# A change to a kernel

A Trainium2 kernel in Tile for eight cores. Each change is traced through the code before it is run; then its result is given, and at the end why.

## The inputs

From the reference program:

~~~python
D_MODEL = 1024
BATCH = 1
SEQ = 2048
DEPTH = 1
PLE_DIM = 256
RWKV_HEADS = 8
RWKV_HEAD_DIM = 64
RWKV_WIDTH = RWKV_HEADS * RWKV_HEAD_DIM
DECAY_LORA = 64
AAA_LORA = 64
MV_LORA = 32
GATE_LORA = 128
LNX_EPS = 64e-5
SWA_Q_HEADS = 8
SWA_KV_HEADS = 2
SWA_HEAD_DIM = 64
SWA_GROUP = SWA_Q_HEADS // SWA_KV_HEADS
SWA_WIDTH = SWA_Q_HEADS * SWA_HEAD_DIM
SWA_KV_WIDTH = SWA_KV_HEADS * SWA_HEAD_DIM
WINDOW = 128
BLOCK = 128
ATTN_SCALE = 1.0 / math.sqrt(SWA_HEAD_DIM)
REL_BUCKETS = 32
REL_MAX_DIST = 128
MIX_WIDTH = RWKV_WIDTH + SWA_WIDTH
D_FF = 4 * D_MODEL
NORM_EPS = 1e-6
RWKV_COLS = 3 * RWKV_WIDTH + DECAY_LORA + AAA_LORA + GATE_LORA
SWA_COLS = SWA_WIDTH + 2 * SWA_KV_WIDTH
IN_COLS = RWKV_COLS + SWA_COLS
kernel_name = "hymba_rwkv7_swa_sink_hybrid"
_drawn_inputs = setup_float32
def setup_float32(seed: int = 0) -> dict:
    key = jax.random.key(0)
    ks = iter(jax.random.split(key, 40))
    f32 = jnp.float32
    def nrm(shape, scale):
        return jax.random.normal(next(ks), shape, f32) * scale
    def gain(shape):
        return 1.0 + nrm(shape, 0.05)
    L, Lm1 = DEPTH, DEPTH - 1
    return {
        "x": nrm((BATCH, SEQ, D_MODEL), 1.0),
        "p": nrm((DEPTH, BATCH, SEQ, PLE_DIM), 1.0),
        "norm_mix_g": gain((L, D_MODEL)),
        "w_in": nrm((L, D_MODEL, IN_COLS), D_MODEL ** -0.5),
        "mu_shift": jax.random.uniform(next(ks), (L, RWKV_COLS), f32),
        "w0": jax.random.uniform(next(ks), (L, RWKV_WIDTH), f32, -5.0, 0.0),
        "w_up": nrm((L, DECAY_LORA, RWKV_WIDTH), 0.1),
        "a0": nrm((L, RWKV_WIDTH), 0.1),
        "a_up": nrm((L, AAA_LORA, RWKV_WIDTH), 0.5 * AAA_LORA ** -0.5),
        "g_up": nrm((L, GATE_LORA, RWKV_WIDTH), GATE_LORA ** -0.5),
        "vres_down": nrm((Lm1, D_MODEL, MV_LORA), D_MODEL ** -0.5),
        "mu_vres": jax.random.uniform(next(ks), (Lm1, MV_LORA), f32),
        "v0": 1.0 + nrm((Lm1, RWKV_WIDTH), 0.1),
        "vres_up": nrm((Lm1, MV_LORA, RWKV_WIDTH), 0.5 * MV_LORA ** -0.5),
        "k_k": 0.85 + nrm((L, RWKV_WIDTH), 0.05),
        "k_a": 1.0 + nrm((L, RWKV_WIDTH), 0.05),
        "r_k": nrm((L, RWKV_HEADS, RWKV_HEAD_DIM), 0.1),
        "lnx_g": gain((L, RWKV_WIDTH)),
        "lnx_b": nrm((L, RWKV_WIDTH), 0.01),
        "sinks": nrm((L, SWA_Q_HEADS), 1.0),
        "rel_bias": nrm((REL_BUCKETS, SWA_Q_HEADS), 0.5),
        "w_out": nrm((L, MIX_WIDTH, D_MODEL), MIX_WIDTH ** -0.5),
        "norm_mlp_g": gain((L, D_MODEL)),
        "w_ff_up": nrm((L, D_MODEL, D_FF), D_MODEL ** -0.5),
        "w_ff_down": nrm((L, D_FF, D_MODEL), D_FF ** -0.5),
        "ple_proj": nrm((L, PLE_DIM, D_MODEL), PLE_DIM ** -0.5),
        "ple_norm_g": gain((L, D_MODEL)),
        "ple_gate": nrm((L, D_MODEL, D_MODEL), D_MODEL ** -0.5),
        "final_norm_g": gain((D_MODEL,)),
    }
def setup_float32(seed=0):
    import zlib
    import numpy as np
    out = dict(_drawn_inputs(seed))
    spreads = {}
    factors = {'w_up': 3.183,
     'a0': 3.799,
     'k_k': 14.715,
     'k_a': 2.73,
     'lnx_g': 3.455,
     'lnx_b': 30.276,
     'sinks': 8.0,
     'ple_norm_g': 3.36,
     'rel_bias': 3.228}
    for name, (base, spread) in spreads.items():
        noise = np.random.default_rng([zlib.crc32(name.encode()), seed]).standard_normal(out[name].shape)
        drawn = base * np.exp(spread * noise) if base else spread * noise
        out[name] = __import__('jax').numpy.asarray(drawn.astype(out[name].dtype))
    for name, factor in factors.items():
        out[name] = (out[name] * factor).astype(out[name].dtype)
    return out
def setup_inputs():
    return {k: jnp.asarray(v).astype(jnp.bfloat16) for k, v in setup_float32(0).items()}
~~~

## The kernel

This version passes the check below. Parts that the changes do not touch are left out, as marked.

~~~python
import math
from contextlib import ExitStack
import ml_dtypes
import numpy as np
import concourse.bass as bass
from concourse import mybir
F32 = mybir.dt.float32
BF = mybir.dt.bfloat16
ACT = mybir.ActivationFunctionType
OP = mybir.AluOpType
AX = mybir.AxisListType
GROUPS = [list(range(8))]
DBG = None
NEG = -1.0e30
NEWTON = 2
def input_shard_spec():
    return {}
def _constants():
    i = np.arange(128)
    same64 = (i[:, None] // 64) == (i[None, :] // 64)
    same16 = (i[:, None] // 16) == (i[None, :] // 16)
    ident = np.eye(128)
# ... lines 23 to 29 left out
    scan = np.tile((np.arange(256) % 64 != 0) * 1.0, (128, 1))
# ... lines 31 to 45 left out
def kernel(tc, ins, outs):
# ... lines 47 to 51 left out
    wd = nc.dram_tensor("relvec", [8, 768], BF, kind="Internal")
    pid = nc.sync.partition_id()
    V, S, G, PE = nc.vector, nc.scalar, nc.gpsimd, nc.tensor
    def dbg(name, ap):
        if DBG is not None:
            d = nc.dram_tensor("dbg_" + name, list(ap.shape), ap.dtype, kind="Internal")
            nc.sync.dma_start(out=d[tuple(slice(None) for _ in ap.shape)], in_=ap)
            DBG.append("dbg_" + name)
# ... lines 60 to 64 left out
    ):
        pools = {}
        def bank(name="b", dt=F32, tag=None):
            tag, bufs = pools[tag or pools["tag"]]
            return pools["pool"].tile([128, 512] if dt == F32 else [128, 1024], dt, name=name, tag=tag, bufs=bufs)
        def use(tag):
            pools["tag"] = tag
        rwx = ExitStack()
        rp = rwx.enter_context(tc.sbuf_pool(name="rw", bufs=1))
        pools["pool"] = pp
        pools.update(prep=("prep", 3), sol=("sol", 3), swa=("swa", 2))
# ... lines 76 to 78 left out
        xin = kp.tile([128, 2, 1024], BF, name="xin")
        W = rp.tile([128, 2, 4, 4, 128], BF, name="W")
        BK = rp.tile([128, 4, 4, 2, 64], BF, name="BK")
        AR = rp.tile([128, 4, 4, 2, 64], BF, name="AR")
        xh = W[:, 0, 0:2].rearrange("p a c t -> p (a c t)")
        xd = ins["x"][0]
        cb = kp.tile([128, 1280], BF, name="cb")
        ident, center, ones = cb[:, 0:128], cb[:, 128:256], cb[:, 256:384]
        mmk, ndk, adk, aok, scanm, flip = cb[:, 384:512], cb[:, 512:640], cb[:, 640:768], cb[:, 768:896], cb[:, 896:1152], cb[:, 1152:1280]
        flag = kp.tile([128, 10], F32, name="flag")
        pr = kp.tile([58, 128], BF, name="pr")
        rows = [("norm_mix_g", 8), ("mu_shift", 14), ("w0", 4), ("a0", 4), ("k_k", 4), ("k_a", 4), ("lnx_g", 4), ("lnx_b", 4), ("norm_mlp_g", 8), ("r_k", 4)]
        off = {}
# ... lines 92 to 95 left out
        def row(eng, nm):
            src = ins[nm][0]
            if nm == "r_k":
                src = src.rearrange("h d -> (h d)")
            n = dict(rows)[nm]
            eng.dma_start(out=pr[off[nm] : off[nm] + n, :], in_=src.rearrange("(b p) -> b p", p=128))
        wtiles = [wp.tile([128, 8, 512], BF, name=f"win{i}", tag="w8k") for i in range(5)]
# ... lines 103 to 105 left out
        def load_win(gi):
            c = order[gi]
            t = wtiles[gi // 2][:, :, (gi % 2) * 256 : (gi % 2) * 256 + 256]
            nc.sync.dma_start(out=t, in_=win_d[:, :, c : c + 256])
            for half in range(2):
                wcol[c + 128 * half] = t[:, :, half * 128 : half * 128 + 128]
        lw = rp.tile([128, 2, 512], BF, name="lw")
        V.memset(lw[:], 0.0)
        gup = rp.tile([128, 512], BF, name="gup")
        hot = rp.tile([33, 768], BF, name="hot")
        rb = rp.tile([33, 8], BF, name="rb")
        snk = rp.tile([128, 8], BF, name="snk")
        pin = rp.tile([128, 2, 256], BF, name="pin")
        gple = rp.tile([128, 1024], BF, name="gple")
        gfin = kp.tile([128, 1024], BF, name="gfin")
        wple = rp.tile([128, 2, 1024], BF, name="wple")
# ... lines 122 to 125 left out
        S.dma_start(out=cb[:], in_=big_d[:, :])
# ... lines 127 to 153 left out
        def stream(pool, tag, src, rows_, i, bufs):
            t = pool.tile([128, 8, 512] if not rows_ else [128, 4, 1024], BF, name="wst", tag=tag, bufs=bufs)
            nc.sync.dma_start(out=t[:], in_=src[:, i * 4 : i * 4 + 4, :] if rows_ else src[:, :, i * 512 : i * 512 + 512])
            return t[:]
# ... lines 158 to 163 left out
        prm = kp.tile([128, 58], F32, name="prm")
        pb = bank("prb", BF, tag="sol")
        PE.transpose(pb[:, 0:58], pr[:], ident[0:58, 0:58])
        V.tensor_copy(out=prm[:], in_=pb[:, 0:58])
        nhalf = kp.tile([128, 8], F32, name="nhalf")
        V.memset(nhalf[:], -0.5)
        I32 = mybir.dt.int32
        def rstd(out, in_, eps, scale=1.0):
            n = out.free_size() if hasattr(out, "free_size") else int(np.prod(out.shape[1:]))
            nw = kp.tile([128, 3, 16], F32, name="nw", bufs=3)
            x, y, t = (nw[:, i, 0:n] for i in range(3))
            V.tensor_scalar(out=x, in0=in_, scalar1=eps, scalar2=None, op0=OP.add)
            V.tensor_scalar(out=y.bitcast(I32), in0=x.bitcast(I32), scalar1=1, scalar2=None, op0=OP.logical_shift_right)
            V.tensor_scalar(out=y.bitcast(I32), in0=y.bitcast(I32), scalar1=-1.0, scalar2=float(0x5F3759DF), op0=OP.mult, op1=OP.add)
            for it in range(NEWTON):
                V.scalar_tensor_tensor(out=t, in0=y, scalar=-0.5, in1=y, op0=OP.mult, op1=OP.mult)
                V.tensor_mul(out=t, in0=t, in1=x)
                if it == NEWTON - 1 and scale != 1.0:
                    V.tensor_scalar(out=t, in0=t, scalar1=1.5, scalar2=scale, op0=OP.add, op1=OP.mult)
                    V.tensor_mul(out=out, in0=t, in1=y)
                else:
                    V.scalar_tensor_tensor(out=out if it == NEWTON - 1 else y, in0=t, scalar=1.5, in1=y, op0=OP.add, op1=OP.mult)
        def rstdp(out, in_, eps):
            G.tensor_scalar(out=out, in0=in_, scalar1=eps, scalar2=None, op0=OP.add)
            G.tensor_tensor(out=out, in0=out, in1=nhalf[:, 0 : out.shape[1]], op=OP.pow)
        def par(nm, i):
            return prm[:, off[nm] + i : off[nm] + i + 1]
        prx = kp.tile([128, 40], F32, name="prx")
        o1 = off["mu_shift"]
        V.tensor_scalar(out=prx[:, 0:14], in0=prm[:, o1 : o1 + 14], scalar1=-1.0, scalar2=1.0, op0=OP.mult, op1=OP.add)
        o1 = off["w0"]
        V.tensor_scalar(out=prx[:, 14:22], in0=prm[:, o1 : o1 + 8], scalar1=0.5, scalar2=None, op0=OP.mult)
        o1 = off["k_a"]
        V.tensor_scalar(out=prx[:, 22:26], in0=prm[:, o1 : o1 + 4], scalar1=0.5, scalar2=None, op0=OP.mult)
        V.tensor_scalar(out=prx[:, 26:30], in0=prm[:, o1 : o1 + 4], scalar1=-0.5, scalar2=1.0, op0=OP.mult, op1=OP.add)
        rkm = rp.tile([128, 4, 128], BF, name="rkm")
        for j in range(4):
            V.tensor_scalar(out=rkm[:, j], in0=ones, scalar1=par("r_k", j), scalar2=None, op0=OP.mult)
        if True:
            ss = kp.tile([128, 3], F32, name="ss")
            rs = kp.tile([128, 3], F32, name="rs")
            junk = BK[:, 0:2].rearrange("p a c b t -> p (a c b t)")
            dg = sp.tile([128, 3, 128], BF, name="dg")
# ... lines 207 to 218 left out
            hT = rp.tile([128, 8, 384], BF, name="hT")
# ... lines 220 to 227 left out
            def proj(blk, out):
                b = bank("zb")
                w = wcol[blk * 128]
                for k in range(8):
                    PE.matmul(b[:, 0:257], lhsT=w[:, k], rhs=hT[:, k, 127:384], start=(k == 0), stop=(k == 7))
                m = sp.tile([128, 256], BF, name="zm", bufs=2)
                S.mul(out=m[:], in_=b[:, 0:256], mul=par("mu_shift", blk))
                V.scalar_tensor_tensor(out=out, in0=b[:, 1:257], scalar=prx[:, blk : blk + 1], in1=m[:], op0=OP.mult, op1=OP.add)
            xwa = rp.tile([128, 256], BF, name="xwa")
            xg = rp.tile([128, 256], BF, name="xg")
# ... lines 238 to 242 left out
            vT = rp.tile([128, 4, 256], BF, name="vT")
            Pend = rp.tile([128, 4, 4], F32, name="Pend")
            E = rp.tile([128, 4, 256], BF, name="E")
            Fb = rp.tile([128, 4, 256], BF, name="Fb")
            GT = rp.tile([128, 4, 4, 64], BF, name="GT")
            BKT = rp.tile([128, 4, 4, 128], BF, name="BKT")
            UV = rp.tile([128, 2, 4, 4, 64], BF, name="UV")
            Rf = rp.tile([128, 4, 4, 64], BF, name="Rf")
            idp = rp.tile([128, 4, 4, 64], BF, name="idp")
            Rg = rp.tile([128, 4, 256], BF, name="Rg")
            Z = rp.tile([128, 5, 4, 128], BF, name="Z")
            XK = rp.tile([128, 4, 4, 128], BF, name="XK")
            zero = rp.tile([128, 512], BF, name="zero")
# ... lines 256 to 259 left out
            idr = rp.tile([128, 4, 64], BF, name="idr")
# ... lines 261 to 264 left out
            NDt = [sp.tile([128, 4, 128], BF, name=f"ND{c}") for c in range(4)]
            ABt = [sp.tile([128, 4, 128], BF, name=f"AB{c}") for c in range(4)]
            PPt = [sp.tile([128, 256], BF, name=f"PP{c}") for c in range(2)]
# ... lines 268 to 272 left out
            def ch(ap):
                return ap.rearrange("p (c t) -> p c t", c=4)
            def m4(out, lhsT, rhs, start=True, stop=True):
                for c in range(4):
                    PE.matmul(out[:, c * 128 : c * 128 + 128], lhsT=lhsT[:, c], rhs=rhs[:, c], start=start, stop=stop, skip_group_check=True)
            def v4(b):
                return b[:].rearrange("p (j t) -> p j t", j=4)
            cnt = [0]
            def evict(out, in_):
                cnt[0] += 1
                if cnt[0] % 2:
                    V.tensor_copy(out=out, in_=in_)
                else:
                    S.copy(out=out, in_=in_)
            tags = dict(AD="t1", A4="t1", ET="t1", N2="t3", X0="t3", X3="t3", A2="t4", X1="t4", AO="t6", X2="t6")
            D4t = [sp.tile([128, 4, 128], BF, name=f"D4{c}") for c in range(4)]
            for c in range(4):
                G.memset(D4t[c][:], 0.0)
            def sol(name):
                return sp.tile([128, 4, 128], BF, name=name, tag=tags[name], bufs=4)
# ... lines 293 to 307 left out
            def cstep(j, name, lhsT, rhs, add=None, block=None):
# ... lines 309 to 315 left out
                t = None if block is not None else sp.tile([128, 4, 64], BF, name=name, tag="c" + name, bufs=4)[:]
# ... lines 317 to 326 left out
            def prep_a(j):
                def tt(name, dt=BF):
                    return sp.tile([128, 256], dt, name=name, bufs=2)
# ... lines 330 to 351 left out
                rf = sp.tile([128, 4], F32, name="rnf", bufs=2)
                rnb = sp.tile([128, 4], BF, name="rnb", bufs=2)
# ... lines 354 to 357 left out
                rn2 = sp.tile([128, 4, 64], BF, name="rn2", bufs=2)
# ... lines 359 to 385 left out
            def front(j):
                ND, AB = NDt[j], ABt[j]
# ... lines 388 to 392 left out
                bkp = sp.tile([128, 4, 128], BF, name="bkp", bufs=2)
# ... lines 394 to 400 left out
                D1 = sp.tile([128, 4, 64], BF, name="D1", bufs=4)
# ... lines 402 to 418 left out
                AD, AO = sol("AD")[:], sol("AO")[:]
# ... lines 420 to 422 left out
            def x0(j, m):
                bx = bank("x0_b", tag=("sol", "prep")[j % 2])
                for c in range(4):
                    for h in range(2):
                        q = half[h]
                        PE.matmul(bx[q, c * 128 : c * 128 + 64], lhsT=AR[:, j, c, 0, :], rhs=ident[:, q], start=True, stop=True, skip_group_check=True)
                        PE.matmul(bx[q, c * 128 + 64 : c * 128 + 128], lhsT=W[:, h, j, c, 0:64], rhs=UV[:, h, j, c, :], start=True, stop=True, skip_group_check=True)
                m["X0"] = sol("X0")[:]
                (S.copy if j % 2 else V.tensor_copy)(out=m["X0"], in_=v4(bx))
# ... lines 432 to 462 left out
            wv8 = rp.tile([8, 768], BF, name="wv8")
# ... lines 464 to 468 left out
            biasN = rp.tile([128, 8, 256], BF, name="biasN")
            biasT = rp.tile([128, 2, 8, 128], BF, name="biasT")
# ... lines 471 to 473 left out
            biasP = rp.tile([128, 8, 128], BF, name="biasP")
# ... lines 475 to 477 left out
            for job in ("A0", "A1", "B0", "A2", "F0", "B1", "A3", "F1", "B2", "F2", "B3", "F3"):
# ... lines 479 to 483 left out
                else:
                    ms.append(front(j))
            for nm, lt, rh, add in chain_steps:
                for j in range(4):
# ... lines 488 to 498 left out
            qT = rp.tile([128, 4, 256], BF, name="qT")
            for j in range(4):
                b = bank("q_b", tag="swa")
                w = wcol[1792 + j * 128]
                for k in range(8):
                    PE.matmul(b[:, 0:256], lhsT=w[:, k], rhs=hT[:, k, 128:384], start=(k == 0), stop=(k == 7))
                S.mul(out=qT[:, j], in_=b[:, 0:256], mul=0.125)
            kTT = rp.tile([128, 2, 384], BF, name="kTT")
            wk, wv = wcol[2304], wcol[2432]
            b = bank("k_b", tag="swa")
            for k in range(8):
                PE.matmul(b[:, 0:384], lhsT=wk[:, k], rhs=hT[:, k], start=(k == 0), stop=(k == 7))
            S.copy(out=kTT[:, 0], in_=b[:, 0:384])
            for h in range(2):
                G.dma_start(out=kTT[half[h], 1], in_=kTT[half[1 - h], 0])
            va = rp.tile([128, 3, 2, 66], BF, name="va")
            V.memset(va[:], 1.0)
            b = bank("v_b2", tag="swa")
            for t in range(3):
                for k in range(8):
                    PE.matmul(b[:, t * 128 : t * 128 + 128], lhsT=hT[:, k, t * 128 : t * 128 + 128], rhs=wv[:, k], start=(k == 0), stop=(k == 7))
            S.copy(out=va[:, :, :, 0:64], in_=b[:, 0:384].rearrange("p (t g d) -> p t g d", t=3, g=2))
            jple = rp.tile([128, 512], BF, name="jple")
            pT = rp.tile([128, 2, 256], BF, name="pT")
            b = bank("pT_b", BF, tag="swa")
            for tb in range(2):
                for k in range(2):
                    PE.transpose(b[:, k * 256 + tb * 128 : k * 256 + tb * 128 + 128], pin[:, tb, k * 128 : k * 128 + 128], ident)
            V.tensor_copy(out=pT[:], in_=b[:, 0:512].rearrange("p (k t) -> p k t", k=2))
            ep = kp.tile([128, 2, 1024], BF, name="ep")
            es = kp.tile([128, 2, 2], F32, name="es")
            er = kp.tile([128, 2], F32, name="er")
            for tb in range(2):
                bs = []
                for n in range(2):
                    b = bank("e_b", tag="swa")
                    for k in range(2):
                        PE.matmul(b[:], lhsT=pT[:, k, tb * 128 : tb * 128 + 128], rhs=wple[:, k, n * 512 : n * 512 + 512], start=(k == 0), stop=(k == 1))
                    S.activation(out=jple[:], in_=b[:], func=ACT.Square, scale=1.0 / 32.0, accum_out=es[:, tb, n : n + 1])
                    bs.append(b)
                V.tensor_add(out=er[:, tb : tb + 1], in0=es[:, tb, 0:1], in1=es[:, tb, 1:2])
                rstdp(er[:, tb : tb + 1], er[:, tb : tb + 1], 1e-6)
                G.tensor_scalar(out=er[:, tb : tb + 1], in0=er[:, tb : tb + 1], scalar1=0.5, scalar2=None, op0=OP.mult)
                for n in range(2):
                    V.scalar_tensor_tensor(out=ep[:, tb, n * 512 : n * 512 + 512], in0=bs[n][:], scalar=er[:, tb : tb + 1], in1=gple[:, n * 512 : n * 512 + 512], op0=OP.mult, op1=OP.mult)
            slx.close()
            xp = xpx.enter_context(tc.sbuf_pool(name="xch", bufs=1, side="right", reuse_waits="tile"))
            LZ = xp.tile([128, 4, 4, 64], BF, name="LZ")
            snd = xp.tile([128, 4, 128], BF, name="snd")
            allz = xp.tile([128, 8, 4, 128], BF, name="allz")
            nmx = rp.tile([128, 2, 2, 4], BF, name="nmx")
            nsk = rp.tile([128, 2, 4], BF, name="nsk")
            esk = rp.tile([128, 2, 2, 4], F32, name="esk")
            swT = kp.tile([128, 4, 256], BF, name="swT")
            Sp = xp.tile([128, 8, 4, 64], BF, name="Sp")
            S0 = xp.tile([128, 4, 64], BF, name="S0")
            V.tensor_scalar(out=nsk[:], in0=snk[:].rearrange("p (j h) -> p h j", h=2), scalar1=-1.0, scalar2=None, op0=OP.mult)
            def local_states():
                for c2 in range(2):
                    b = bank("lz_b", tag="sol")
                    for i in range(2):
                        for j in range(4):
                            for h in range(2):
                                q = half[h]
                                col = i * 256 + j * 64
                                PE.matmul(b[q, col : col + 64], lhsT=BKT[:, j, c2 * 2 + i, q], rhs=UV[:, h, j, c2 * 2 + i, :], start=True, stop=True, skip_group_check=True)
                    evict(LZ[:, c2 * 2 : c2 * 2 + 2], b[:].rearrange("p (c j t) -> p c j t", c=2, j=4))
            def chain(c):
                bz = [bank("z_b", tag="sol") for h in range(2)]
                for j in range(4):
                    for h in range(2):
                        q = half[h]
                        if c < 3:
                            PE.matmul(bz[h][q, j * 128 : j * 128 + 128], lhsT=GT[q, j, c, :], rhs=Z[q, c, j, :], start=(j == 0), stop=False, skip_group_check=True)
                        else:
                            PE.matmul(bz[h][q, j * 128 : j * 128 + 64], lhsT=GT[q, j, c, :], rhs=Z[q, c, j, 0:64], start=(j == 0), stop=False, skip_group_check=True)
                            PE.matmul(bz[h][q, j * 128 + 64 : j * 128 + 128], lhsT=Z[q, c, j, 64:128], rhs=GT[q, j, c, :], start=False, stop=False, skip_group_check=True)
                for h in range(2):
                    q = half[h]
                    PE.matmul(bz[h][q, :].rearrange("p (j t) -> p j t", j=4)[:, :, 0:64], lhsT=ident[q, q], rhs=LZ[q, c], start=False, stop=True, skip_group_check=True)
                for h in range(2):
                    q = half[h]
                    dst = snd[q] if c == 3 else Z[q, c + 1]
                    (S.copy if h else V.tensor_copy)(out=dst, in_=bz[h][q, :].rearrange("p (j t) -> p j t", j=4))
            def logits(tb, jj):
                bs = [bank("lg_b", tag="swa") for h in range(2)]
                for h in range(2):
                    hs = slice(h + 4 * jj, h + 4 * jj + 3, 2)
                    b3 = bs[h][:].rearrange("p (j t) -> p j t", j=2)
                    if tb == 0:
                        PE.matmul(b3[:, :, 0:128], lhsT=flip, rhs=biasP[:, hs, :], start=True, stop=False, skip_group_check=True)
                        PE.matmul(b3[:, :, 128:256], lhsT=flip, rhs=biasN[:, hs, 128:256], start=False, stop=False, skip_group_check=True)
                    else:
                        PE.matmul(bs[h][:], lhsT=flip, rhs=biasN[:, hs, :], start=True, stop=False, skip_group_check=True)
                for i in range(2):
                    for h in range(2):
                        q = half[h]
                        j = jj * 2 + i
                        PE.matmul(bs[h][:, i * 256 : i * 256 + 256], lhsT=qT[q, j, tb * 128 : tb * 128 + 128], rhs=kTT[q, (j // 2) ^ h, tb * 128 : tb * 128 + 256], start=False, stop=True, skip_group_check=True)
                for h in range(2):
                    V.tensor_reduce(out=nmx[:, tb, h, jj * 2 : jj * 2 + 2], in_=bs[h][:].rearrange("p (j t) -> p j t", j=2), axis=AX.X, op=OP.max, negate=True)
                if jj == 1:
                    V.tensor_tensor(out=nmx[:, tb], in0=nmx[:, tb], in1=nsk[:], op=OP.min)
                    V.tensor_sub(out=esk[:, tb], in0=nmx[:, tb], in1=nsk[:])
                    S.activation(out=esk[:, tb], in_=esk[:, tb], func=ACT.Exp)
            PTs = {}
            def probs(tb, kb):
                if kb == 0:
                    PTs[tb] = rp.tile([128, 2, 2, 512], BF, name="PT", bufs=2)
                PT = PTs[tb]
                bs = [bank("lt_b", tag="swa") for h in range(2)]
                t0 = (tb + kb) * 128
                for h in range(2):
                    PE.matmul(bs[h][:], lhsT=flip, rhs=biasT[:, kb, h:8:2, :], start=True, stop=False, skip_group_check=True)
                    for j in range(4):
                        PE.matmul(bs[h][:, j * 128 : j * 128 + 128], lhsT=nmx[:, tb, h, j : j + 1].to_broadcast([128, 128]), rhs=ident, start=False, stop=False, skip_group_check=True)
                for j in range(4):
                    for h in range(2):
                        q = half[h]
                        PE.matmul(bs[h][:, j * 128 : j * 128 + 128], lhsT=kTT[q, (j // 2) ^ h, t0 : t0 + 128], rhs=qT[q, j, tb * 128 : tb * 128 + 128], start=False, stop=True, skip_group_check=True)
                for h in range(2):
                    S.activation(out=PT[:, kb, h], in_=bs[h][:], func=ACT.Exp, bias=flag[:, 1:2] if (tb == 0 and kb == 0) else 0.0)
            sos = {}
            def pv(tb):
                PT = PTs[tb]
                so = sos[tb] = xp.tile([128, 4, 2, 64], BF, name="so", bufs=2)
                for h in range(2):
                    b = bank("pv_b", tag="swa")
                    for j in range(4):
                        for kb in range(2):
                            PE.matmul(b[:, j * 66 : j * 66 + 65], lhsT=PT[:, kb, h, j * 128 : j * 128 + 128], rhs=va[:, tb + kb, j // 2, 0:65], start=(kb == 0), stop=(kb == 1))
                    b3 = b[:, 0:264].rearrange("p (j t) -> p j t", j=4)
                    den = xp.tile([128, 4], F32, name="den", bufs=2)
                    V.tensor_add(out=den[:], in0=b3[:, :, 64], in1=esk[:, tb, h])
                    V.reciprocal(out=den[:], in_=den[:])
                    V.tensor_mul(out=so[:, :, h, :], in0=b3[:, :, 0:64], in1=den[:].unsqueeze(2).to_broadcast([128, 4, 64]))
            def swt(tb):
                b = bank("swt_b", BF, tag="swa")
                for j in range(4):
                    PE.transpose(b[:, j * 128 : j * 128 + 128], sos[tb][:, j].rearrange("p h d -> p (h d)"), ident)
                S.copy(out=swT[:, :, tb * 128 : tb * 128 + 128], in_=b[:, 0:512].rearrange("p (j t) -> p j t", j=4))
            Y = []
            def local_outputs():
                Y.extend([bank("yE", tag="prep"), bank("yO", tag="prep")])
                for h in range(2):
                    PE.matmul(Y[h][:], lhsT=zero[:, 0:128], rhs=zero[:], start=True, stop=False, skip_group_check=True)
                for c in range(4):
                    t0 = (c % 2) * 64
                    for h in range(2):
                        for j in range(4):
                            col = (c // 2) * 256 + j * 64
                            PE.matmul(Y[h][t0 : t0 + 64, col : col + 64], lhsT=W[:, h, j, c, 64:128], rhs=UV[:, h, j, c, :], start=False, stop=False, skip_group_check=True)
                for c in range(1, 4):
                    t0 = (c % 2) * 64
                    for j in range(4):
                        for h in range(2):
                            q = half[h]
                            col = (c // 2) * 256 + j * 64
                            PE.matmul(Y[h][t0 : t0 + 64, col : col + 64], lhsT=Rf[q, j, c, :], rhs=Z[q, c, j, 0:64], start=False, stop=False, skip_group_check=True)
            def carry_queries():
                for c in range(1, 4):
                    bq = [bank("rg_b", tag="sol") for h in range(2)]
                    for j in range(4):
                        for h in range(2):
                            q = half[h]
                            PE.matmul(bq[h][q, j * 64 : j * 64 + 64], lhsT=Z[q, c, j, 64:128], rhs=Rf[q, j, c, :], start=True, stop=True)
                    for h in range(2):
                        q = half[h]
                        evict(Rg[q, :, c * 64 : c * 64 + 64], bq[h][q, 0:256].rearrange("p (j t) -> p j t", j=4))
            def prefix(r):
                bp = [bank("sp_b", tag="sol") for h in range(2)]
                for h in range(2):
                    q = half[h]
                    PE.matmul(bp[h][q, 0:256], lhsT=ident[q, q], rhs=allz[q, r, :, 0:64], start=True, stop=False, skip_group_check=True)
                for j in range(4):
                    for h in range(2):
                        q = half[h]
                        rhs = Sp[q, r, j, :] if r > 1 else allz[q, 0, j, 0:64]
                        PE.matmul(bp[h][q, j * 64 : j * 64 + 64], lhsT=allz[q, r, j, 64:128], rhs=rhs, start=False, stop=True, skip_group_check=True)
                for h in range(2):
                    q = half[h]
                    (S.copy if h else V.tensor_copy)(out=Sp[q, r + 1], in_=bp[h][q, 0:256].rearrange("p (j t) -> p j t", j=4))
                if r == 1:
                    V.tensor_scalar(out=S0[:], in0=allz[:, 0, :, 0:64], scalar1=flag[:, 3:4], scalar2=None, op0=OP.mult)
                V.scalar_tensor_tensor(out=S0[:], in0=Sp[:, r + 1], scalar=flag[:, 3 + r : 4 + r], in1=S0[:], op0=OP.mult, op1=OP.add)
            def carried_outputs():
                for tb in range(2):
                    for j in range(4):
                        for h in range(2):
                            q = half[h]
                            col = tb * 256 + j * 64
                            if tb:
                                PE.matmul(Y[h][:, col : col + 64], lhsT=Rg[q, j, 128:256], rhs=S0[q, j, :], start=False, stop=True, skip_group_check=True)
                            else:
                                PE.matmul(Y[h][0:64, col : col + 64], lhsT=Rf[q, j, 0, :], rhs=S0[q, j, :], start=False, stop=True, skip_group_check=True)
                                PE.matmul(Y[h][64:128, col : col + 64], lhsT=Rg[q, j, 64:128], rhs=S0[q, j, :], start=False, stop=True, skip_group_check=True)
            yT = kp.tile([128, 4, 256], BF, name="yT")
            yhs = {}
            def norm(tb):
                sqy = xp.tile([128, 2, 4, 64], F32, name="sqy", bufs=2)
                vs = xp.tile([128, 2, 4], F32, name="vs", bufs=2)
                yh = yhs[tb] = xp.tile([128, 4, 2, 64], BF, name="yh", bufs=2)
                y3 = [Y[h][:, tb * 256 : tb * 256 + 256].rearrange("p (j t) -> p j t", j=4) for h in range(2)]
                for h in range(2):
                    S.activation(out=sqy[:, h], in_=y3[h], func=ACT.Square, scale=0.125)
                V.tensor_reduce(out=vs[:].rearrange("p h j -> p (h j)"), in_=sqy[:].rearrange("p h j t -> p (h j) t"), axis=AX.X, op=OP.add)
                vsf = vs[:].rearrange("p h j -> p (h j)")
                rstd(vsf, vsf, 64e-5)
                for h in range(2):
                    V.tensor_mul(out=yh[:, :, h, :], in0=y3[h], in1=vs[:, h].unsqueeze(2).to_broadcast([128, 4, 64]))
            def gate(tb):
                b = bank("yt_b", BF, tag="sol")
                for j in range(4):
                    PE.transpose(b[:, j * 128 : j * 128 + 128], yhs[tb][:, j].rearrange("p h d -> p (h d)"), ident)
                tsl = slice(tb * 128, tb * 128 + 128)
                V.tensor_mul(out=yT[:, :, tsl], in0=b[:, 0:512].rearrange("p (j t) -> p j t", j=4), in1=E[:, :, tsl])
                V.tensor_add(out=yT[:, :, tsl], in0=yT[:, :, tsl], in1=Fb[:, :, tsl])
            x1 = xp.tile([128, 2, 1024], F32, name="x1")
            uT = xp.tile([128, 8, 256], BF, name="uT")
            sc = xp.tile([128, 8], F32, name="sc")
            jk = xp.tile([128, 1024], BF, name="jk")
            ob = {}
            def outproj(part, tb):
                tsl = slice(tb * 128, tb * 128 + 128)
                for n in range(2):
                    if part == 0:
                        ob[tb, n] = bank("o_b", tag=("swa", "sol")[tb])
                    b = ob[tb, n]
                    for k in range(4):
                        src = (yT if part else swT)[:, k, tsl]
                        PE.matmul(b[:], lhsT=src, rhs=wout[n][:, k if part else k + 4], start=(part == 0 and k == 0), stop=(part == 1 and k == 3))
            with tc.manual_schedule(engines={mybir.EngineType.PE}):
                local_states()
                chain(0)
                logits(0, 0)
# ... lines 734 to 741 left out
                    cc.wait_inc(recv, inc, acquire=[allz[:]])
                logits(1, 1)
                local_outputs()
                carry_queries()
                probs(0, 0)
                prefix(1)
                probs(0, 1)
                prefix(2)
                probs(1, 0)
                prefix(3)
                probs(1, 1)
                prefix(4)
                pv(0)
                prefix(5)
                pv(1)
                prefix(6)
                swt(0)
                swt(1)
                carried_outputs()
                outproj(0, 0)
                outproj(0, 1)
                for tb in range(2):
                    norm(tb)
                for tb in range(2):
                    gate(tb)
                for tb in range(2):
                    outproj(1, tb)
        dbg("yT", yT[:])
        dbg("swT", swT[:])
        dbg("ep", ep[:])
        for tb in range(2):
            for n in range(2):
                nsl = slice(n * 512, n * 512 + 512)
                V.tensor_add(out=x1[:, tb, nsl], in0=ob[tb, n][:], in1=xin[:, tb, nsl])
                S.activation(out=jk[:, nsl], in_=x1[:, tb, nsl], func=ACT.Square, scale=1.0 / 32.0, accum_out=sc[:, tb * 2 + n : tb * 2 + n + 1])
        for tb in range(2):
            tsl = slice(tb * 128, tb * 128 + 128)
            s0 = sc[:, tb * 2 : tb * 2 + 1]
            G.tensor_add(out=s0, in0=s0, in1=sc[:, tb * 2 + 1 : tb * 2 + 2])
            rstdp(s0, s0, 1e-6)
            u = xp.tile([128, 1024], BF, name="u", bufs=2)
            V.tensor_scalar(out=u[:, 0:512], in0=x1[:, tb, 0:512], scalar1=s0, scalar2=None, op0=OP.mult)
            S.mul(out=u[:, 512:1024], in_=x1[:, tb, 512:1024], mul=s0)
            b = bank("ut_b", BF, tag="prep")
            for k in range(8):
                PE.transpose(b[:, k * 128 : k * 128 + 128], u[:, k * 128 : k * 128 + 128], ident)
            gm = prm[:, off["norm_mlp_g"] : off["norm_mlp_g"] + 8]
            V.tensor_mul(out=uT[:, 0:4, tsl], in0=b[:, 0:512].rearrange("p (k t) -> p k t", k=4), in1=gm[:, 0:4].unsqueeze(2).to_broadcast([128, 4, 128]))
            for k in range(4, 8):
                S.mul(out=uT[:, k, tsl], in_=b[:, k * 128 : k * 128 + 128], mul=gm[:, k : k + 1])
        dbg("x1", x1[:])
        rwx.close()
        with tc.sbuf_pool(name="ff", bufs=1, reuse_waits="tile") as fp:
            wup += [stream(fp, "wB", wup_d, False, i, 7) for i in range(3, 8)]
            wdn = [stream(fp, "wB", wdn_d, True, i, 7) for i in range(2)]
            wdn += [stream(wp, "w8k", wdn_d, True, i, 5) for i in range(2, 7)]
            wdn += [stream(fp, "wB", wdn_d, True, 7, 7)]
            wgate = [stream(fp, "wB", wg_d, False, i, 7) for i in range(2)]
            hid = fp.tile([128, 32, 256], BF, name="hid")
            for f2 in range(16):
                b = bank("up_b", tag=("sol", "swa")[f2 % 2])
                for i in range(2):
                    f = f2 * 2 + i
                    for k in range(8):
                        PE.matmul(b[:, i * 256 : i * 256 + 256], lhsT=wup[f // 4][:, k, (f % 4) * 128 : (f % 4) * 128 + 128], rhs=uT[:, k], start=(k == 0), stop=(k == 7), skip_group_check=True)
                r = fp.tile([128, 512], BF, name="relu", bufs=3)
                S.activation(out=r[:], in_=b[:], func=ACT.Relu)
                V.tensor_mul(out=hid[:, f2 * 2 : f2 * 2 + 2].rearrange("p a t -> p (a t)"), in0=r[:], in1=r[:])
            outd = outs[0][0].rearrange("(r t p) f -> t p r f", r=8, p=128)
            def down(tb, n):
                a = bank("dn_b", tag="prep")
                for f in range(32):
                    PE.matmul(a[:], lhsT=hid[:, f, tb * 128 : tb * 128 + 128], rhs=wdn[f // 4][:, f % 4, n * 512 : n * 512 + 512], start=(f == 0), stop=(f == 31))
                return a
            def tail(tb, accs):
                x2 = fp.tile([128, 1024], F32, name="x2")
                x2b = fp.tile([128, 1024], BF, name="x2b")
                x2T = fp.tile([128, 8, 128], BF, name="x2T")
                for n in range(2):
                    nsl = slice(n * 512, n * 512 + 512)
                    V.tensor_add(out=x2b[:, nsl], in0=accs[n][:], in1=x1[:, tb, nsl])
                    b = bank("x2t_b", BF, tag="sol")
                    for k in range(4):
                        PE.transpose(b[:, k * 128 : k * 128 + 128], x2b[:, n * 512 + k * 128 : n * 512 + k * 128 + 128], ident)
                    S.copy(out=x2T[:, n * 4 : n * 4 + 4], in_=b[:, 0:512].rearrange("p (k t) -> p k t", k=4))
                    V.tensor_add(out=x2[:, nsl], in0=accs[n][:], in1=x1[:, tb, nsl])
                gt = fp.tile([128, 1024], BF, name="gt")
                xg3 = fp.tile([128, 1024], BF, name="xg3")
                fin = fp.tile([128, 1024], BF, name="fin", bufs=2)
                s0 = sc[:, 4 + tb * 2 : 5 + tb * 2]
                s1 = sc[:, 5 + tb * 2 : 6 + tb * 2]
                for n in range(2):
                    nsl = slice(n * 512, n * 512 + 512)
# ... lines 835 to 845 left out
                every = fp.tile([128, 8, 1024], BF, name="every", bufs=1)
# ... lines 847 to 856 left out
~~~

## The check

Each version is built for the chip and then run in the instruction-level simulator with its race detector on. The run must end, and the outputs must be finite and agree with the reference within bounds. A version can fail by a data race, a semaphore race, a deadlock, NaN or inf, wrong values, a read of memory that it has not written, or a refusal by the build. The simulator fills memory that was never written with NaN and refuses most reads of bytes that still belong to an earlier tile. Tile gives a tile its slot at its first write; tiles of one tag take their slots in the order in which the code first writes them, while other ready work may be reordered; a deadlock over slots is found when the kernel is built.

## Change 1, to the kernel above

~~~diff
--- before.py
+++ after.py
@@ -518,29 +518,6 @@
                 for k in range(8):
                     PE.matmul(b[:, t * 128 : t * 128 + 128], lhsT=hT[:, k, t * 128 : t * 128 + 128], rhs=wv[:, k], start=(k == 0), stop=(k == 7))
             S.copy(out=va[:, :, :, 0:64], in_=b[:, 0:384].rearrange("p (t g d) -> p t g d", t=3, g=2))
-            jple = rp.tile([128, 512], BF, name="jple")
-            pT = rp.tile([128, 2, 256], BF, name="pT")
-            b = bank("pT_b", BF, tag="swa")
-            for tb in range(2):
-                for k in range(2):
-                    PE.transpose(b[:, k * 256 + tb * 128 : k * 256 + tb * 128 + 128], pin[:, tb, k * 128 : k * 128 + 128], ident)
-            V.tensor_copy(out=pT[:], in_=b[:, 0:512].rearrange("p (k t) -> p k t", k=2))
-            ep = kp.tile([128, 2, 1024], BF, name="ep")
-            es = kp.tile([128, 2, 2], F32, name="es")
-            er = kp.tile([128, 2], F32, name="er")
-            for tb in range(2):
-                bs = []
-                for n in range(2):
-                    b = bank("e_b", tag="swa")
-                    for k in range(2):
-                        PE.matmul(b[:], lhsT=pT[:, k, tb * 128 : tb * 128 + 128], rhs=wple[:, k, n * 512 : n * 512 + 512], start=(k == 0), stop=(k == 1))
-                    S.activation(out=jple[:], in_=b[:], func=ACT.Square, scale=1.0 / 32.0, accum_out=es[:, tb, n : n + 1])
-                    bs.append(b)
-                V.tensor_add(out=er[:, tb : tb + 1], in0=es[:, tb, 0:1], in1=es[:, tb, 1:2])
-                rstdp(er[:, tb : tb + 1], er[:, tb : tb + 1], 1e-6)
-                G.tensor_scalar(out=er[:, tb : tb + 1], in0=er[:, tb : tb + 1], scalar1=0.5, scalar2=None, op0=OP.mult)
-                for n in range(2):
-                    V.scalar_tensor_tensor(out=ep[:, tb, n * 512 : n * 512 + 512], in0=bs[n][:], scalar=er[:, tb : tb + 1], in1=gple[:, n * 512 : n * 512 + 512], op0=OP.mult, op1=OP.mult)
             slx.close()
             xp = xpx.enter_context(tc.sbuf_pool(name="xch", bufs=1, side="right", reuse_waits="tile"))
             LZ = xp.tile([128, 4, 4, 64], BF, name="LZ")
@@ -648,23 +625,24 @@
                         for j in range(4):
                             col = (c // 2) * 256 + j * 64
                             PE.matmul(Y[h][t0 : t0 + 64, col : col + 64], lhsT=W[:, h, j, c, 64:128], rhs=UV[:, h, j, c, :], start=False, stop=False, skip_group_check=True)
-                for c in range(1, 4):
-                    t0 = (c % 2) * 64
-                    for j in range(4):
-                        for h in range(2):
-                            q = half[h]
-                            col = (c // 2) * 256 + j * 64
-                            PE.matmul(Y[h][t0 : t0 + 64, col : col + 64], lhsT=Rf[q, j, c, :], rhs=Z[q, c, j, 0:64], start=False, stop=False, skip_group_check=True)
-            def carry_queries():
-                for c in range(1, 4):
-                    bq = [bank("rg_b", tag="sol") for h in range(2)]
-                    for j in range(4):
-                        for h in range(2):
-                            q = half[h]
-                            PE.matmul(bq[h][q, j * 64 : j * 64 + 64], lhsT=Z[q, c, j, 64:128], rhs=Rf[q, j, c, :], start=True, stop=True)
-                    for h in range(2):
-                        q = half[h]
-                        evict(Rg[q, :, c * 64 : c * 64 + 64], bq[h][q, 0:256].rearrange("p (j t) -> p j t", j=4))
+            def state_outputs(c):
+                t0 = (c % 2) * 64
+                for j in range(4):
+                    for h in range(2):
+                        q = half[h]
+                        col = (c // 2) * 256 + j * 64
+                        PE.matmul(Y[h][t0 : t0 + 64, col : col + 64], lhsT=Rf[q, j, c, :], rhs=Z[q, c, j, 0:64], start=False, stop=False, skip_group_check=True)
+            def carry_queries(c):
+                b = bank("rg_b", tag="swa")
+                b2 = bank("rg_b", tag="swa")
+                bq = [b, b2]
+                for j in range(4):
+                    for h in range(2):
+                        q = half[h]
+                        PE.matmul(bq[h][q, j * 64 : j * 64 + 64], lhsT=Z[q, c, j, 64:128], rhs=Rf[q, j, c, :], start=True, stop=True)
+                for h in range(2):
+                    q = half[h]
+                    (S.copy if h else V.tensor_copy)(out=Rg[q, :, c * 64 : c * 64 + 64], in_=bq[h][q, 0:256].rearrange("p (j t) -> p j t", j=4))
             def prefix(r):
                 bp = [bank("sp_b", tag="sol") for h in range(2)]
                 for h in range(2):
@@ -694,20 +672,22 @@
                                 PE.matmul(Y[h][64:128, col : col + 64], lhsT=Rg[q, j, 64:128], rhs=S0[q, j, :], start=False, stop=True, skip_group_check=True)
             yT = kp.tile([128, 4, 256], BF, name="yT")
             yhs = {}
-            def norm(tb):
-                sqy = xp.tile([128, 2, 4, 64], F32, name="sqy", bufs=2)
-                vs = xp.tile([128, 2, 4], F32, name="vs", bufs=2)
-                yh = yhs[tb] = xp.tile([128, 4, 2, 64], BF, name="yh", bufs=2)
-                y3 = [Y[h][:, tb * 256 : tb * 256 + 256].rearrange("p (j t) -> p j t", j=4) for h in range(2)]
-                for h in range(2):
-                    S.activation(out=sqy[:, h], in_=y3[h], func=ACT.Square, scale=0.125)
-                V.tensor_reduce(out=vs[:].rearrange("p h j -> p (h j)"), in_=sqy[:].rearrange("p h j t -> p (h j) t"), axis=AX.X, op=OP.add)
-                vsf = vs[:].rearrange("p h j -> p (h j)")
+            def norm():
+                sqy = xp.tile([128, 2, 8, 64], F32, name="sqy")
+                vs = xp.tile([128, 2, 2, 4], F32, name="vs")
+                for h in range(2):
+                    S.activation(out=sqy[:, h], in_=Y[h][:].rearrange("p (j t) -> p j t", j=8), func=ACT.Square, scale=0.125)
+                for h in range(2):
+                    V.tensor_reduce(out=vs[:, h].rearrange("p a j -> p (a j)"), in_=sqy[:, h], axis=AX.X, op=OP.add)
+                vsf = vs[:].rearrange("p h a j -> p (h a j)")
                 rstd(vsf, vsf, 64e-5)
-                for h in range(2):
-                    V.tensor_mul(out=yh[:, :, h, :], in0=y3[h], in1=vs[:, h].unsqueeze(2).to_broadcast([128, 4, 64]))
+                for tb in range(2):
+                    yhs[tb] = xp.tile([128, 4, 2, 64], BF, name="yh", bufs=2)
+                    for h in range(2):
+                        y3 = Y[h][:, tb * 256 : tb * 256 + 256].rearrange("p (j t) -> p j t", j=4)
+                        V.tensor_mul(out=yhs[tb][:, :, h, :], in0=y3, in1=vs[:, h, tb].unsqueeze(2).to_broadcast([128, 4, 64]))
             def gate(tb):
-                b = bank("yt_b", BF, tag="sol")
+                b = bank("yt_b", BF, tag="prep")
                 for j in range(4):
                     PE.transpose(b[:, j * 128 : j * 128 + 128], yhs[tb][:, j].rearrange("p h d -> p (h d)"), ident)
                 tsl = slice(tb * 128, tb * 128 + 128)
@@ -717,16 +697,57 @@
             uT = xp.tile([128, 8, 256], BF, name="uT")
             sc = xp.tile([128, 8], F32, name="sc")
             jk = xp.tile([128, 1024], BF, name="jk")
+            ep = kp.tile([128, 2, 1024], BF, name="ep")
+            def embed(tb):
+                b = bank("pT_b", BF, tag="prep")
+                for k in range(2):
+                    PE.transpose(b[:, k * 128 : k * 128 + 128], pin[:, tb, k * 128 : k * 128 + 128], ident)
+                pT = xp.tile([128, 2, 128], BF, name="pT", bufs=2)
+                V.tensor_copy(out=pT[:], in_=b[:, 0:256].rearrange("p (k t) -> p k t", k=2))
+                es = xp.tile([128, 2], F32, name="es", bufs=2)
+                bs = []
+                for n in range(2):
+                    b = bank("e_b", tag="prep")
+                    for k in range(2):
+                        PE.matmul(b[:], lhsT=pT[:, k], rhs=wple[:, k, n * 512 : n * 512 + 512], start=(k == 0), stop=(k == 1))
+                    S.activation(out=jk[:, 0:512], in_=b[:], func=ACT.Square, scale=1.0 / 32.0, accum_out=es[:, n : n + 1])
+                    bs.append(b)
+                G.tensor_add(out=es[:, 0:1], in0=es[:, 0:1], in1=es[:, 1:2])
+                rstdp(es[:, 0:1], es[:, 0:1], 1e-6)
+                G.tensor_scalar(out=es[:, 0:1], in0=es[:, 0:1], scalar1=0.5, scalar2=None, op0=OP.mult)
+                for n in range(2):
+                    V.scalar_tensor_tensor(out=ep[:, tb, n * 512 : n * 512 + 512], in0=bs[n][:], scalar=es[:, 0:1], in1=gple[:, n * 512 : n * 512 + 512], op0=OP.mult, op1=OP.mult)
             ob = {}
             def outproj(part, tb):
                 tsl = slice(tb * 128, tb * 128 + 128)
                 for n in range(2):
                     if part == 0:
-                        ob[tb, n] = bank("o_b", tag=("swa", "sol")[tb])
+                        ob[tb, n] = bank("o_b", tag=("sol", "swa")[tb])
                     b = ob[tb, n]
                     for k in range(4):
                         src = (yT if part else swT)[:, k, tsl]
                         PE.matmul(b[:], lhsT=src, rhs=wout[n][:, k if part else k + 4], start=(part == 0 and k == 0), stop=(part == 1 and k == 3))
+            def residual(tb):
+                for n in range(2):
+                    nsl = slice(n * 512, n * 512 + 512)
+                    V.tensor_add(out=x1[:, tb, nsl], in0=ob[tb, n][:], in1=xin[:, tb, nsl])
+                    S.activation(out=jk[:, nsl], in_=x1[:, tb, nsl], func=ACT.Square, scale=1.0 / 32.0, accum_out=sc[:, tb * 2 + n : tb * 2 + n + 1])
+                s0 = sc[:, tb * 2 : tb * 2 + 1]
+                G.tensor_add(out=s0, in0=s0, in1=sc[:, tb * 2 + 1 : tb * 2 + 2])
+                rstdp(s0, s0, 1e-6)
+            def normed(tb):
+                tsl = slice(tb * 128, tb * 128 + 128)
+                s0 = sc[:, tb * 2 : tb * 2 + 1]
+                u = xp.tile([128, 1024], BF, name="u", bufs=2)
+                V.tensor_scalar(out=u[:, 0:512], in0=x1[:, tb, 0:512], scalar1=s0, scalar2=None, op0=OP.mult)
+                S.mul(out=u[:, 512:1024], in_=x1[:, tb, 512:1024], mul=s0)
+                b = bank("ut_b", BF, tag=("sol", "prep")[tb])
+                for k in range(8):
+                    PE.transpose(b[:, k * 128 : k * 128 + 128], u[:, k * 128 : k * 128 + 128], ident)
+                gm = prm[:, off["norm_mlp_g"] : off["norm_mlp_g"] + 8]
+                V.tensor_mul(out=uT[:, 0:4, tsl], in0=b[:, 0:512].rearrange("p (k t) -> p k t", k=4), in1=gm[:, 0:4].unsqueeze(2).to_broadcast([128, 4, 128]))
+                for k in range(4, 8):
+                    S.mul(out=uT[:, k, tsl], in_=b[:, k * 128 : k * 128 + 128], mul=gm[:, k : k + 1])
             with tc.manual_schedule(engines={mybir.EngineType.PE}):
                 local_states()
                 chain(0)
@@ -742,53 +763,43 @@
                     cc.wait_inc(recv, inc, acquire=[allz[:]])
                 logits(1, 1)
                 local_outputs()
-                carry_queries()
                 probs(0, 0)
+                probs(0, 1)
                 prefix(1)
-                probs(0, 1)
+                state_outputs(1)
                 prefix(2)
+                state_outputs(2)
+                prefix(3)
+                state_outputs(3)
+                prefix(4)
+                carry_queries(1)
+                prefix(5)
+                carry_queries(2)
+                prefix(6)
+                carry_queries(3)
+                carried_outputs()
+                norm()
+                pv(0)
                 probs(1, 0)
-                prefix(3)
+                swt(0)
                 probs(1, 1)
-                prefix(4)
-                pv(0)
-                prefix(5)
+                outproj(0, 0)
                 pv(1)
-                prefix(6)
-                swt(0)
+                gate(0)
+                gate(1)
                 swt(1)
-                carried_outputs()
-                outproj(0, 0)
+                outproj(1, 0)
+                residual(0)
                 outproj(0, 1)
-                for tb in range(2):
-                    norm(tb)
-                for tb in range(2):
-                    gate(tb)
-                for tb in range(2):
-                    outproj(1, tb)
+                outproj(1, 1)
+                residual(1)
+                embed(0)
+                normed(0)
+                normed(1)
+                embed(1)
         dbg("yT", yT[:])
         dbg("swT", swT[:])
         dbg("ep", ep[:])
-        for tb in range(2):
-            for n in range(2):
-                nsl = slice(n * 512, n * 512 + 512)
-                V.tensor_add(out=x1[:, tb, nsl], in0=ob[tb, n][:], in1=xin[:, tb, nsl])
-                S.activation(out=jk[:, nsl], in_=x1[:, tb, nsl], func=ACT.Square, scale=1.0 / 32.0, accum_out=sc[:, tb * 2 + n : tb * 2 + n + 1])
-        for tb in range(2):
-            tsl = slice(tb * 128, tb * 128 + 128)
-            s0 = sc[:, tb * 2 : tb * 2 + 1]
-            G.tensor_add(out=s0, in0=s0, in1=sc[:, tb * 2 + 1 : tb * 2 + 2])
-            rstdp(s0, s0, 1e-6)
-            u = xp.tile([128, 1024], BF, name="u", bufs=2)
-            V.tensor_scalar(out=u[:, 0:512], in0=x1[:, tb, 0:512], scalar1=s0, scalar2=None, op0=OP.mult)
-            S.mul(out=u[:, 512:1024], in_=x1[:, tb, 512:1024], mul=s0)
-            b = bank("ut_b", BF, tag="prep")
-            for k in range(8):
-                PE.transpose(b[:, k * 128 : k * 128 + 128], u[:, k * 128 : k * 128 + 128], ident)
-            gm = prm[:, off["norm_mlp_g"] : off["norm_mlp_g"] + 8]
-            V.tensor_mul(out=uT[:, 0:4, tsl], in0=b[:, 0:512].rearrange("p (k t) -> p k t", k=4), in1=gm[:, 0:4].unsqueeze(2).to_broadcast([128, 4, 128]))
-            for k in range(4, 8):
-                S.mul(out=uT[:, k, tsl], in_=b[:, k * 128 : k * 128 + 128], mul=gm[:, k : k + 1])
         dbg("x1", x1[:])
         rwx.close()
         with tc.sbuf_pool(name="ff", bufs=1, reuse_waits="tile") as fp:
~~~

### Trace

1. The hunks, in order.
   - Hunk 1 removes `jple`, `pT` (rp), `ep`, `es`, `er` (kp) and the embedding block, with its "swa" banks.
   - Hunk 2 splits `state_outputs(c)` out of `local_outputs`. `carry_queries(c)` now takes two "swa" banks and evicts by V and S.
   - Hunk 3 makes `norm()` one pass over both `tb`, and moves `gate` to "prep".
   - Hunk 4 adds `embed(tb)` ("prep", xp tiles `pT`, `es`), swaps the `outproj` tags, and adds `residual` and `normed`.
   - Hunk 5 reorders the manual PE section and removes the later loops.

2. Are the moved embedding inputs alive? `pin`, `wple` and `gple` are rp tiles, and `rwx.close()` follows the last `embed(1)`. `ep` has a kp slot, as `swT` and `yT` do, and both halves are written before `tail`. Later ff tiles that take rp's bytes must wait for the last accessor. Those are the weight streams, which no `embed` instruction needs, so no cycle arises. Lifetimes hold.

3. Do the Y groups keep their sums? The zero matmul with `start=True` covers 128 partitions and 512 columns of `Y[h]`, and everything after uses `start=False`. `state_outputs(1..3)` keeps t0 = 64, 0, 64 and col = j*64, then 256 + j*64 twice, as the old loop did. No other first matmul enters those two banks while they are live. Per the Trainium skill's PSUM page, a `first_mm` clears bits only in its own bank, so the interleaved prefix and carry groups leave Y alone.

4. Is Rg complete before `carried_outputs`? It reads columns 64:128 and 128:256. `carry_queries(1)`, `(2)` and `(3)` write 64:128, 128:192 and 192:256 on both halves q. All three precede it. Each j has a single start/stop matmul into its own 64 columns. A later `start=True` clears bits, not data, so earlier columns survive. V reads bank 0 and S reads bank 1, so they are different banks.

5. Shapes in `norm()`. `Y[h]` viewed as 8 x 64 is ordered (tb, j). `vs[:, h]` is [2, 4] flattened to 8, and the reduce writes 8 values. `vsf` is 2*2*4 = 16 values, and `nw` is `[128, 3, 16]`: exactly full. `vs[:, h, tb]` is 4 values, broadcast over 64. The tb = 0 part uses columns 0:256 and the tb = 1 part 256:512, matching `carried_outputs`. The Square has no bias, and scale 0.125 squared gives 1/64. The values agree.

6. "swa" (2 slots), in PE order. Each `logits`, `probs` and `carry_queries` call takes two banks and releases them by S or V reads. Then `pv(0)` takes two in turn, `probs(1,0)` two, `swt(0)` one, `probs(1,1)` two, `pv(1)` two, `swt(1)` one, and `outproj(0,1)` two held to `residual(1)`. Between `outproj(0,1)` and `residual(1)` stands only `outproj(1,1)`, which takes no bank. Every release needs only results of earlier PE work.

7. "sol" (3 slots). Prefixes take two each, released by the Sp copies. `outproj(0,0)` takes two, held across `probs(1,1)`..`gate(1)` until `residual(0)`. No "sol" request comes between. `normed(0)` comes after `residual(0)` and takes one. No wait loops back.

8. "prep" (3 slots). yE and yO hold two until the yh multiplies of `norm()`. `gate(0)` may take the third, and `gate(1)` a released one. `embed(0)` takes pT_b plus two e_b. The transposes need only `pin`, and the e_b matmuls need only V's `pT` copy. Both e_b are held until V's product with `es`, which needs S, then G: no later PE work. `normed(1)` then takes a slot, and `embed(1)` three more, each after such releases. Is a deadlock possible if `embed(1)` holds two e_b while needing a third? pT_b is freed by the copy before the matmuls, so two suffice. No deadlock.

9. The split accumulation of `ob[0, n]`. `outproj(0,0)` starts with k = 0..3 from `swT`, needing columns 0:128 only, which `swt(0)` wrote. `gate(0)` writes `yT` columns 0:128 before `outproj(1,0)` closes the group. For tb = 1, `swt(1)` and `gate(1)` both precede. Weights `wout[n]` are indexed as before. `residual` reads `ob` after stop.

10. Engines and operands. G touches `es`, `sc` and `nhalf`, all SBUF, so the no-PSUM rule for GpSimd holds. `es[:, 0:1]` has `shape[1]` = 1 for `nhalf`. Accumulators fill `es[:, 0]` and `es[:, 1]` before G adds them. `jk` is written by S alone, and nothing reads it. The V instructions with ob, bs or Y operands have one PSUM tensor each.

11. `normed`: `s0` is made in `residual(tb)`, then u is scaled and transposed to 1024 bf16 columns, one bank. `uT` gets k 0:4 from V and 4:8 from S. V and S read the same bank, but Tile serialises a same-bank pair of two engines within one tile. `x1` is written by `residual` first. Nothing reads early.

12. Space in the ff phase, printed tiles padded to 32 B. ff: 57344 + 16384 + 3072 + 4096 + 4 x 2048 + 4096 + 16384 = 109568. wp: 40960. kp: xin 4096, cb 2560, gfin 2048, ep 4096, swT and yT 4096, small ones about 1408, so 18304. xp: LZ 2048, snd 1024, allz 8192, Sp 4096, S0 512, so 2048, den 64, sqy 4096, vs 64, yh 2048, x1 8192, uT 4096, sc 32, jk 2048, u 4096 = 42656, plus new pT 1024 and es 64 = 43744. Total 212576. The Trainium skill's SBUF page gives about 208 KiB usable, leaving a few hundred bytes. Before the change the total was 64 more in kp and 1088 less in xp: 211552. Tiles in omitted lines (`tail` among them) could use those bytes, so this sum fits on what is printed, with a thin margin.

13. Space while rp is live: rp loses 2048 and xp gains 1088, so that phase shrinks after `slx.close()`; `rp` without `jple` and `pT` also helps the earlier phase.

14. Weighing. Bank order, accumulation, shapes and lifetimes all close. The riskiest new access is `embed` reading `pin`, `wple` and `gple` at the very end; `rwx.close()` after it and Tile's release waits close that. The only remaining doubt is the thin margin against unseen tiles. The forecast is a pass, with a build refusal for space as the next likeliest outcome.

Verdict before the run: it passes the check (chance of passing: 77 in 100).

### Result

The version passed the check.

## Why change 1 passed

A near version deadlocked:

~~~text
concourse.bass_interp.DeadlockException: Deadlock detected!
Tile wst_2264 (needed by I-2265, InstDMACopy from kernel.py::156) is waiting for a slot of tag 'w8k' of pool 'wA' (bufs=5); all of that tag's slots are held by wst_169, wst_171, wst_173, wst_175, wst_177.
Tile pv_b_2092 (needed by I-2093, InstMatmult from kernel.py::606) is waiting for a slot of tag 'swa' of pool 'ps' (bufs=2); all of that tag's slots are held by o_b_2074, o_b_2079.
If the tiles on a line above must be live at the same time, raise bufs= for their tag or give some of them another tag.
[cut]
~~~

From that version to this one:

~~~diff
--- before.py
+++ after.py
@@ -723,5 +723,5 @@
                 for n in range(2):
                     if part == 0:
-                        ob[tb, n] = bank("o_b", tag=("swa", "sol")[tb])
+                        ob[tb, n] = bank("o_b", tag=("sol", "swa")[tb])
                     b = ob[tb, n]
                     for k in range(4):
@@ -742,5 +742,5 @@
                 V.tensor_scalar(out=u[:, 0:512], in0=x1[:, tb, 0:512], scalar1=s0, scalar2=None, op0=OP.mult)
                 S.mul(out=u[:, 512:1024], in_=x1[:, tb, 512:1024], mul=s0)
-                b = bank("ut_b", BF, tag=("sol", "swa")[tb])
+                b = bank("ut_b", BF, tag=("sol", "prep")[tb])
                 for k in range(8):
                     PE.transpose(b[:, k * 128 : k * 128 + 128], u[:, k * 128 : k * 128 + 128], ident)
@@ -781,10 +781,10 @@
                 norm()
                 pv(0)
+                probs(1, 0)
                 swt(0)
-                probs(1, 0)
                 probs(1, 1)
                 outproj(0, 0)
+                pv(1)
                 gate(0)
-                pv(1)
                 gate(1)
                 swt(1)
~~~

The weakest place is the pair of `outproj` banks. PE follows `manual_schedule` order, and `outproj(0, tb)` opens two accumulators that stay live until `residual(tb)` reads them, after `outproj(1, tb)`.

In the passing version `ob[tb, n] = bank("o_b", tag=("sol", "swa")[tb])` puts the tb = 0 pair in "sol" (3 slots). Between `outproj(0, 0)` and `residual(0)` come `pv(1)`, `gate(0)`, `gate(1)`, `swt(1)` and `outproj(1, 0)`. These use "swa" and "prep" or existing banks, so none asks "sol". The tb = 1 pair takes "swa" after `swt(1)`, the last other "swa" user in the manual section; the next printed request, `up_b`, comes after `residual(1)`.

The near version had `("swa", "sol")[tb]`. `outproj(0, 0)` filled both "swa" slots, and the later `pv(1)` needed one. The message says so: `pv_b_2092` waits for 'swa' (bufs=2), held by `o_b_2074` and `o_b_2079`. Their release needs `outproj(1, 0)`, which stands behind `pv(1)` on PE. The `wst_2264` wait on 'w8k' is likely a consequence.

Moving `gate(0)` behind `pv(1)` leaves `pv(1)` after `outproj(0, 0)`. The exchange of `swt(0)` and `probs(1, 0)` stands before `outproj(0, 0)`, and `ut_b`, whose tag also changed, is asked for only after `residual(1)`. So the `o_b` tag is the cure. The original kernel used "swa" there safely because `pv(1)` and both `swt` calls preceded `outproj(0, 0)`. The slot rule comes from the message and the code.

On a chip. No chip run of this version is shown, and a pass in the simulator leaves that open.

The trace in hindsight. Steps 6 and 7 decided it: they follow both held accumulator pairs and find no request on their tags before their release.

Step 7 is false in "held across `probs(1,1)`..`gate(1)`": `probs(1, 1)` precedes `outproj(0, 0)`. The calls between are `pv(1)`, `gate(0)`, `gate(1)`, `swt(1)` and `outproj(1, 0)`; the conclusion stands.

Step 2 is too narrow in "Those are the weight streams": the ff pool also holds `hid`, `relu` and the tiles of `tail`, and the printed code does not show which of them take rp's bytes. No `embed` instruction needs any of these either, so its conclusion stands.

Step 12 recounts to 109568 + 40960 + 18304 + 43744 = 212576, leaving a few hundred bytes. It rests on partly unprinted code; the pass settles that the build found room. Step 10's "nothing reads it" holds for the printed lines only, since `tail` is partly left out.

To carry over. When a manually ordered PE section is reordered, list for each accumulator held open across calls the slots of its tag and every later request on that tag before its release.
